# A change to a kernel

A Trainium2 kernel in Tile. Each change is traced through the code before it is run; then its result is given, and at the end why.

## The inputs

From the reference program:

~~~python
D_MODEL = 1024
BATCH = 1
SEQ = 256
DEPTH = 1
MEM_LEN = 256
MEM_HEADS = 4
MEM_HEAD_DIM = D_MODEL // MEM_HEADS
A_HEADS = 8
A_HEAD_DIM = 64
A_WIDTH = A_HEADS * A_HEAD_DIM
MOBA_BLOCK = 256
MOBA_TOPK = 3
B_HEADS = 4
B_QK_DIM = 64
B_V_DIM = 2 * B_QK_DIM
B_QK_WIDTH = B_HEADS * 2 * B_QK_DIM
B_WIDTH = B_HEADS * B_V_DIM
MIX_WIDTH = A_WIDTH + B_WIDTH
IN_WIDTH = 3 * A_WIDTH + 2 * B_QK_WIDTH + B_WIDTH
IN_SPLITS = [A_WIDTH, 2 * A_WIDTH, 3 * A_WIDTH, 3 * A_WIDTH + B_QK_WIDTH, 3 * A_WIDTH + 2 * B_QK_WIDTH]
N_ATT_HEADS = A_HEADS + B_HEADS
REL_BUCKETS = 32
REL_MAX_DIST = 128
D_FF = -(-8 * D_MODEL // (3 * 256)) * 256
Q_BLOCK = 128
EPS = 1e-6
NEG_INF = -1e30
DEPTH_2 = 2
HEAD_DIM = 64
ATTN_Q_HEADS = 8
ATTN_KV_HEADS = 2
ATTN_GROUP = ATTN_Q_HEADS // ATTN_KV_HEADS
WINDOW = 128
ATTN_BLOCK = 128
ROPE_THETA = 10000.0
ATTN_WIDTH = ATTN_Q_HEADS * HEAD_DIM
KV_WIDTH = ATTN_KV_HEADS * HEAD_DIM
CONV_WIDTH = D_MODEL // 2
SHORT_CONV_K = 3
GLA_HEADS = 4
def setup_inputs(seed=0):
    out = dict(first_inputs(seed))
    for name, value in second_inputs(seed + 1).items():
        if name != "x":
            out[name + "_2"] = value
    return out
def setup_inputs(seed=0):
    import zlib
    import numpy as np
    out = dict(_drawn_inputs(seed))
    spreads = {}
    factors = {'moba_out_g': 3.037,
     'diff_subln_g': 3.437,
     'cross_norm_g': 8.0,
     'mem_norm_g': 8.0,
     'ffn_norm_g': 3.022,
     'ffn_conv_b_2': 3.083,
     'ple_norm_2': 5.677,
     'hy_q_norm_2': 8.0,
     'hy_k_norm_2': 8.0,
     'gla_gate_bias_2': 2.961,
     'gla_o_norm_2': 3.019,
     'hy_sinks_2': 6.493}
    for name, (base, spread) in spreads.items():
        noise = np.random.default_rng([zlib.crc32(name.encode()), seed]).standard_normal(out[name].shape)
        drawn = base * np.exp(spread * noise) if base else spread * noise
        out[name] = __import__('jax').numpy.asarray(drawn.astype(out[name].dtype))
    for name, factor in factors.items():
        out[name] = (out[name] * factor).astype(out[name].dtype)
    return out
~~~

## The kernel

This version passes the check below. Parts that the changes do not touch are left out, as marked.

~~~python
import math
from contextlib import ExitStack
import numpy as np
import concourse.bass as bass
import concourse.tile as tile
from concourse import mybir
from concourse._compat import with_exitstack
F32 = mybir.dt.float32
F32R = mybir.dt.float32r
I32 = mybir.dt.int32
AF = mybir.ActivationFunctionType
ALU = mybir.AluOpType
# ... lines 13 to 15 left out
P = 128
D = 1024
S = 256
DFF = 2816
EPS = 1e-6
NEG = -1e30
LAMBDA_INIT = 0.8 - 0.6 * math.exp(-0.3 * 0)
MAGIC = 12582912.0
C1 = 6.28125
C2 = float(np.float32(2 * math.pi - C1))
C3 = float(np.float32(2 * math.pi - C1 - C2))
LEVELS = (64, 32, 16, 8, 4, 2, 1)
def _constants():
# ... lines 29 to 31 left out
    win = np.where(np.concatenate([t[None, :] > t[:, None], t[None, :] <= t[:, None]], 1), 0.0, NEG).astype(np.float32)
# ... lines 33 to 43 left out
    freq = (np.float32(10000.0) ** (-np.arange(0, 64, 2, dtype=np.float32) / np.float32(64))).astype(np.float32)
# ... lines 45 to 48 left out
def body(ctx: ExitStack, tc: tile.TileContext, a, out):
    nc = tc.nc
    const = ctx.enter_context(tc.tile_pool(name="const", bufs=1))
# ... lines 52 to 63 left out
    def T4(dt=F32):
        return s4.tile([P, 1024], dt, tag="s4", name=nm("a"))
    def T4k(dt=F32):
        return T4(dt).rearrange("p (k t) -> p k t", k=4)
    def T2(dt=F32):
        return t2.tile([P, 512], dt, tag="t2", name=nm("t"))
    def SM(n, tag):
        return sm.tile([P, n], F32, tag=tag, name=nm(tag))
    def BM():
        return ps.tile([P, 512], F32, tag="mm", name=nm("mm"))
    def BA():
        return pa.tile([P, 512], F32, tag="at", name=nm("at"))
    def BO():
        return po.tile([P, 512], F32, tag="ob", name=nm("ob"))
    def bc(ap, shape):
        return ap.to_broadcast(shape)
    small = nc.gpsimd.dma_start
    ident = const.tile([P, P], F32, name="ident")
    nc.sync.dma_start(ident, a["c_ident"])
    def vec(ap):
        return ap.rearrange("(k p) -> k p", p=P)
    def row_bcast(ap, n):
        return ap.rearrange("(o n) -> o n", o=1).to_broadcast([P, n])
    def columns(dst, aps, dma=small):
        raw, o = const.tile([P, P], F32, tag="rows", bufs=4, name=nm("rows")), 0
        for ap in aps:
            dma(raw[o:o + ap.shape[0], :], ap)
            o += ap.shape[0]
        def finish():
            b = BA()
            nc.tensor.transpose(b[:, :o], raw[:o, :], ident[:o, :o])
            nc.vector.tensor_copy(dst, b[:, :o])
        return finish
    gain = {}
    def gains(items, dma=small):
        tl = const.tile([P, sum(ap.shape[0] for _, ap in items)], F32, name=nm("gain"))
        o = 0
        for n, ap in items:
            gain[n] = tl[:, o:o + ap.shape[0]]
            o += ap.shape[0]
# ... lines 104 to 110 stand in the diff
    nc.sync.dma_start(xtok[0], xin[:, :, :512])
    gains([("mix", vec(a["mix_norm_g"][0]))], nc.sync.dma_start)()
    tri = const.tile([P, P], F32, name="tri")
    win = const.tile([P, S], F32, name="win")
    lvl = const.tile([P, len(LEVELS), 64], I32, name="lvl")
    gmoba = const.tile([P, 512], F32, name="gmoba")
    gsub = const.tile([P, P], F32, name="gsub")
    ggla = const.tile([P, 256], F32, name="ggla")
    gq = const.tile([P, 64], F32, name="gq")
    gk = const.tile([P, 64], F32, name="gk")
    FC = const.tile([P, 2, 4, 44], F32, name="FC")
    plan = []
    def plan_F(groups, k0s=(0, 4), nk=8):
        for k0 in k0s:
            for cols in groups:
                segs, o = [], 0
                for src, c0, wd in cols:
                    segs.append((src, k0, c0, wd, o))
                    o += wd
                plan.append((segs, min(4, nk - k0), o))
    def plan_T(src, c0, W, nk=8):
        plan_F([[(src, c0, W)]], range(0, nk, 4), nk)
    def plan_all():
# ... lines 134 to 137 left out
        def ffn(up, gate0, down):
            for j in range(0, DFF, 256):
                plan_F([[(gate0[0], gate0[1] + j, 256), (up[0], up[1] + j, 256)]])
            for half in range(2):
                plan_F([[(down, half * 512, 512)]], range(0, 22, 4), 22)
# ... lines 143 to 172 left out
    loads, copies, splits = [0], [0, 0], [0, 0]
    def load(part=None):
        c = loads[0]
        if c == len(plan):
            return
        segs, nk, W = plan[c]
# ... lines 179 to 182 left out
        for src, k0, c0, wd, o in segs:
            if part is not None:
                c0, wd, o = c0 + part * P, P, part * P
            nc.sync.dma_start(
                raws[c][:, :nk, o:o + wd],
                src[k0 * P:(k0 + nk) * P, c0:c0 + wd].rearrange("(k p) c -> p k c", p=P),
            )
    def split_first(f):
# ... lines 191 to 193 left out
        if f == 3:
            copies[0] = splits[0] = 1
            load()
    def step(at):
        c, k = at
        at[:] = [c, k + 1] if k + 1 < plan[c][1] else [c + 1, 0]
        return c, k, plan[c][2]
    def copy_next():
        if copies[0] < len(plan):
            c, k, W = step(copies)
            if k == 0:
                parts[c] = tuple(wp.tile([P, 4, 512], F32R, tag=g, name=nm(g)) for g in ("wh", "wl"))
            nc.scalar.copy(parts[c][0][:, k, :W], raws[c][:, k, :W])
    def split_next():
        if splits[0] < len(plan):
            if copies == splits:
                copy_next()
            c, k, W = step(splits)
            wh, wl = parts[c]
            nc.vector.tensor_sub(wl[:, k, :W], raws[c][:, k, :W], wh[:, k, :W])
            if splits[1] == 0:
                load()
    use = [0]
# ... lines 217 to 236 stand in the diff
    later = []
    def after(n, f):
        later.append([n, f])
    def quarter():
# ... lines 241 to 245 left out
    def flush():
        while later:
            quarter()
    side = []
    def tick():
        while side:
            try:
                next(side[0])
                return
            except StopIteration:
                side.pop(0)
# ... lines 257 to 263 stand in the diff
            if groups > 1 and k0 != k0s[0]:
                drain()
            kn = min(4, nk - k0)
            for g in range(groups):
                wh, wl = take()
                for f in range(4):
                    ahead(f)
                    b = f // 2
                    dst = banks[g][b][:, (f % 2) * S:(f % 2) * S + S]
                    for k in range(kn):
                        hi, lo = h[k0 + k]
                        for w, x in ((wh, hi), (wh, lo), (wl, hi)):
                            nc.tensor.matmul(dst, w[:, k, f * P:(f + 1) * P], x, start=n[g][b] == 0, stop=n[g][b] == tot - 1)
# ... lines 277 to 283 stand in the diff
        banks = [BM() for _ in range(2)]
        n, tot = [0, 0], nk * 3
        for k0 in range(0, nk, 4):
            kn = min(4, nk - k0)
            wh, wl = take()
            for t in range(2):
                for k in range(kn):
# ... lines 291 to 293 left out
                    for x, w in ((hi, wh), (hi, wl), (lo, wh)):
                        nc.tensor.matmul(banks[t][:, :W], x[:, t * P:(t + 1) * P], w[:, k, :W],
# ... lines 296 to 300 left out
        return banks
    def new_h():
        hs = []
        for _ in range(2):
# ... lines 305 to 307 left out
    def transposes(src, kp):
        b = v3(BA(), 2)
# ... lines 310 to 313 left out
    def trans_in(src, h, half, kp, gn):
        b, k0 = transposes(src, kp), half * 4 + kp * 2
        for j in range(2):
            nc.scalar.activation(h[k0 + j][0], b[:, j, :], AF.Copy, scale=gn[:, k0 + j:k0 + j + 1])
        for j in range(2):
            nc.vector.scalar_tensor_tensor(h[k0 + j][1], b[:, j, :], gn[:, k0 + j:k0 + j + 1], h[k0 + j][0], ALU.mult, ALU.subtract)
    def sumsq(src, ss, half):
        for t in range(2):
            junk = T2()
            nc.scalar.activation(junk, src[:, t, :], AF.Square, accum_out=ss[:, half * 2 + t:half * 2 + t + 1])
    def rsqrt_mean(ss, n, width, tag=None, r=None):
        v, q = SM(n, "v"), SM(n, "q")
        r = SM(n, tag) if r is None else r
# ... lines 327 to 338 left out
    def row_tile(tag="rbc"):
        return sm.tile([P, S], F32, tag=tag, bufs=2, name=nm(tag))
    def row_scale(r, rb):
        b = BA()
        for t in range(2):
            dg = T2()
            nc.vector.tensor_scalar(dg[:, :P], ident, r[:, t:t + 1], None, ALU.mult)
            nc.tensor.matmul(b[:, t * P:(t + 1) * P], ones, dg[:, :P], start=True, stop=True)
        nc.vector.tensor_copy(rb, b[:, :S])
    def squares(scale=None):
        acc, end = T2(), []
        def square(i):
            sq = acc if i == 0 else T2()
            if scale is None:
                nc.scalar.activation(v3(sq, 2), XT[:, 2 * i:2 * i + 2, :], AF.Square)
            else:
                for j in range(2):
                    k = 2 * i + j
                    nc.scalar.activation(sq[:, j * S:(j + 1) * S], XT[:, k, :], AF.Square, scale=scale[:, k:k + 1])
            if i == 3:
                end.append(sq)
            elif i:
                nc.vector.tensor_add(acc, acc, sq)
                if i == 2:
                    nc.vector.tensor_add(acc[:, :S], acc[:, :S], acc[:, S:])
        def total():
            b = BA()
            for t in range(2):
                for i, z in enumerate((acc[:, :S], end[0][:, :S], end[0][:, S:])):
                    nc.tensor.matmul(b[:, t:t + 1], z[:, t * P:(t + 1) * P], ones[:, :1], start=i == 0, stop=i == 2)
            return b[:, :2]
        return square, total
    def add_in(i, bank):
        xs = XT[:, 2 * i:2 * i + 2, :].rearrange("p k t -> p (k t)")
        nc.vector.tensor_add(xs, bank, xs)
    def split_x(h, i, g):
        for k in (2 * i, 2 * i + 1):
            hi, lo = h[k]
            nc.scalar.activation(hi, XT[:, k, :], AF.Copy, scale=g[:, k:k + 1])
# ... lines 378 to 385 stand in the diff
            for half in range(2):
                group_F(h, 1, range(0, nk, 4), nk, done=lambda i, b: done(half * 2 + i, b))
    def norm_hook(g):
        h = new_h()
        square, total = squares()
        def hook(i):
# ... lines 392 to 398 stand in the diff
            after(at[1], lambda: row_scale(rs, rbc))
        return rs, rbc
    def v3(b, n):
        return b.rearrange("p (j t) -> p j t", j=n)
    def rb2(rb, n=2):
        return rb.unsqueeze(1).to_broadcast([P, n, S])
# ... lines 405 to 412 left out
    tab = const.tile([64, 12], F32, name="tab")
    nc.gpsimd.memset(tab[32:33], NEG)
    oneh, lamr = T2(), T2()
    small(tab[:32], a["rel_bias_table"])
    small(oneh[:33, :384], a["c_onehot"])
    small(lamr[:, :256], row_bcast(a["diff_lambda"][0].rearrange("a b -> (a b)"), 256))
    rs, rbc = SM(2, "rs"), row_tile()
# ... lines 420 to 426 left out
    def start():
# ... lines 428 to 432 left out
        for _ in range(4):
            split_next()
        for half in range(2):
            sumsq(xtok[half], ss, half)
        s = SM(2, "ssum")
# ... lines 438 to 444 stand in the diff
        yield
        lambdas()
    side.append(start())
    bias = []
    def bias_rows():
        rb_ps = BA()
        nc.tensor.matmul(rb_ps[:12, :384], tab[:33, :], oneh[:33, :384], start=True, stop=True)
        rrow = T2()
        nc.vector.tensor_scalar(rrow[:12, :384], rb_ps[:12, :384], 8.0, None, ALU.mult)
        for g in range(3):
            skew = dr.tile([4, P, 384], F32, name=nm("skew"))
            small(skew, rrow[4 * g:4 * g + 4, :384].unsqueeze(1).to_broadcast([4, P, 384]))
            bias.append(T4k())
            small(bias[g], bass.AP(skew.tensor, skew.offset + 127, [[383, P], [P * 384, 4], [1, S]]))
    small(gmoba, row_bcast(a["moba_out_g"][0], 512))
    small(gsub, row_bcast(a["diff_subln_g"][0], P))
    more_gains = gains([("mem", vec(a["mem_norm_g"][0])), ("cross", vec(a["cross_norm_g"][0])), ("ffn", vec(a["ffn_norm_g"][0])),
           ("fin", vec(a["final_norm_g"]))]
          + [(f"{k}{i}", vec(a[f"{k}_norm_2"][i])) for i in range(2) for k in ("mix", "ffn", "ple")]
          + [("hyc", a["hy_conv_w_2"][0].rearrange("t (k p) -> (t k) p", p=P))])
    def scaled(dst, bank, rb, n, scale=None):
        if scale is None:
# ... lines 467 to 475 stand in the diff
        o = T4()[:, :2 * W].rearrange("p (t w) -> p t w", t=2)
        for t in range(2):
            nc.scalar.activation(o[:, t, :], banks[t][:, :W], AF.Copy, scale=r[:, t:t + 1])
        return o
    def half_rows(tl, hd):
        return tl[(hd % 2) * 64:(hd % 2) * 64 + 64, hd // 2, :]
    def scores(t, heads, qf, kf, bf, init, nmx, sums):
        n = S if t else P
# ... lines 484 to 486 left out
        for h0 in range(0, len(heads), per):
            hs = heads[h0:h0 + per]
            b = BA()
# ... lines 490 to 492 left out
            lg = T2()
            for j, hd in enumerate(hs):
                nc.vector.tensor_tensor_reduce(
                    lg[:, j * n:(j + 1) * n], b[:, j * n:(j + 1) * n], bf(hd)[:, S - n:], -0.125,
                    init(hd), ALU.add, ALU.min, nmx[:, hd:hd + 1])
            for j, hd in enumerate(hs):
                nc.scalar.activation(lg[:, j * n:(j + 1) * n], lg[:, j * n:(j + 1) * n], AF.Exp, scale=-1.0,
                                     bias=nmx[:, hd:hd + 1], accum_out=sums[:, hd:hd + 1])
                outs[hd] = lg[:, j * n:(j + 1) * n]
        return outs
    def probs_T(t, probs):
# ... lines 504 to 506 left out
        for h0 in range(0, len(heads), per):
            hs = heads[h0:h0 + per]
            b = BA()
# ... lines 510 to 513 left out
            pt, n = T2(), len(hs) * nb * P
# ... lines 515 to 566 left out
    def head_norm(o3, nh, width, extra, tag):
        s = SM(nh, tag + "s")
        for i in range(nh):
            junk = T2()
            nc.scalar.activation(junk[:, :width], o3[:, i, :], AF.Square, accum_out=s[:, i:i + 1])
        r = rsqrt_mean(s, nh, width, tag)
        if extra != 1.0:
            nc.vector.tensor_scalar(r, r, extra, None, ALU.mult)
        return r
    nlam = const.tile([P, 1], F32, name="nlam")
    def lambdas():
        lv = lamr[:, :256].rearrange("p (a b c) -> p a b c", a=2, b=2)
        lp = lamr[:, 256:384].rearrange("p (a c) -> p a c", a=2)
        nc.vector.tensor_mul(lp, lv[:, :, 0, :], lv[:, :, 1, :])
        lsum = SM(2, "lsum")
# ... lines 582 to 588 stand in the diff
    mixA = (T4k(F32R), T4k(F32R))
    def moba_post(t, st, ob):
        nmx, sums, rc = st
        nc.vector.reciprocal(rc, sums)
        o = T2()
        nc.vector.tensor_mul(o.rearrange("p (h d) -> p h d", h=8), v3(ob, 8), bc(rc.unsqueeze(2), [P, 8, 64]))
        junk, s1 = T2(), SM(1, "s1")
        nc.scalar.activation(junk, o, AF.Square, accum_out=s1)
        r1 = rsqrt_mean(s1, 1, 512, "r1")
        nc.vector.scalar_tensor_tensor(o, o, r1, gmoba, ALU.mult, ALU.mult)
        return o
    side.append(attend(
        lambda t, hs, st: scores(t, hs, lambda x: half_rows(qa, x), lambda x: half_rows(ka, x),
# ... lines 602 to 612 stand in the diff
            for kp in range(2):
                trans_in(memt[half], hm, half, kp, gain["mem"])
                yield
            sumsq(memt[half], ssm, half)
# ... lines 617 to 621 left out
        row_scale(rsm, rbm)
    side.append(memory())
    vb = proj_T(h, 512, rs)
    drain()
    mixB = (T4k(F32R), T4k(F32R))
    def diff_mid(t, hs, e, st):
# ... lines 628 to 631 left out
        for hd in range(a0 // 2, (a0 + n) // 2):
            m0, m1 = 2 * hd, 2 * hd + 1
            nc.vector.tensor_scalar(e[m1], e[m1], rc[:, m1:m1 + 1], nlam, ALU.mult, ALU.mult)
            nc.vector.scalar_tensor_tensor(e[m0], e[m0], rc[:, m0:m0 + 1], e[m1], ALU.mult, ALU.add)
            pd[hd] = e[m0]
        return pd
    def diff_post(t, st, ob):
        o3 = v3(ob, 4)
        r4 = head_norm(o3, 4, P, 1.0 - LAMBDA_INIT, "r4")
        o = T2()
        nc.vector.tensor_mul(v3(o, 4), o3, bc(r4.unsqueeze(2), [P, 4, P]))
        nc.vector.tensor_mul(v3(o, 4), v3(o, 4), bc(gsub.unsqueeze(1), [P, 4, P]))
        return o
    side.append(attend(
# ... lines 646 to 652 stand in the diff
    h, total, hook = norm_hook(gain["cross"])
    residual(mix, 8, hook)
    rs, rbc = norm_rest(total)
    oc = [(T4k(F32R), T4k(F32R)) for _ in range(2)]
    def cross(c, q):
        nmx, sums, rc = SM(4, "cn"), SM(4, "cs"), SM(4, "cr")
        def score(hd):
            sb = v3(BA(), 2)
            for t in range(2):
                for k in range(2):
                    nc.tensor.matmul(sb[:, t, :], q[:, 2 * hd + k, t * P:(t + 1) * P], KT[c][:, 2 * hd + k, :],
                                     start=k == 0, stop=k == 1)
            nc.vector.tensor_reduce(nmx[:, 2 * hd:2 * hd + 2], sb, AX.X, ALU.max, negate=True)
            pr = T2()
            for t in range(2):
                i = 2 * hd + t
                nc.scalar.activation(pr[:, t * S:(t + 1) * S], sb[:, t, :], AF.Exp, bias=nmx[:, i:i + 1],
# ... lines 670 to 672 left out
        def norm(hd, pr):
            for t in range(2):
                i = 2 * hd + t
                nc.vector.tensor_scalar(pr[:, t * S:(t + 1) * S], pr[:, t * S:(t + 1) * S], rc[:, i:i + 1], None, ALU.mult)
        def pT(pr):
            b = BA()
# ... lines 679 to 681 left out
            pt = T2()
            nc.scalar.copy(pt, b)
            return pt
        def pv(hd, pt):
            ob = v3(BA(), 2)
            for k in range(2):
                for s in range(2):
                    nc.tensor.matmul(ob[:, k, :], V[c][:, s, hd * S + k * P:hd * S + (k + 1) * P], pt[:, s * S:(s + 1) * S],
# ... lines 690 to 699 left out
        norm(1, p1)
        yield
        pv(0, p0)
        p1 = pT(p1)
# ... lines 704 to 710 stand in the diff
    h, total, hook = norm_hook(gain["ffn"])
    residual(och, 8, hook)
    rs, rbc = norm_rest(total)
    def new_gu():
        tiles = [(T4k(F32R), T4k(F32R)) for _ in range(6)]
        return tiles, [(tiles[k // 4][0][:, k % 4, :], tiles[k // 4][1][:, k % 4, :]) for k in range(22)]
    def put_pair(p, tiles, j):
        hi, lo = tiles[j // 4]
        k = j % 4
        split(v3(p, 2), hi[:, k:k + 2, :], lo[:, k:k + 2, :])
# ... lines 721 to 727 stand in the diff
            else:
                u = T2()
# ... lines 730 to 736 stand in the diff
    square, total2 = squares(gain["fin"])
    def hook_both(i):
        hook(i)
        square(i)
    residual(gu, 22, hook_both)
    rt, rbc = SM(2, "rt"), row_tile()
    def norm_twice():
        rs, rs2, rq, rbf = SM(2, "rs"), SM(2, "rs2"), SM(2, "rq"), row_tile("rbm")
        def stats():
            rsqrt_mean(total(), 2, D, r=rs)
            b = total2()
            nc.vector.tensor_mul(rq, rs, rs)
            nc.vector.tensor_mul(rq, rq, b)
            rsqrt_mean(rq, 2, D, r=rs2)
            nc.vector.tensor_mul(rt, rs, rs2)
        def scale(k):
# ... lines 753 to 806 stand in the diff
    bk = group_T(h, 256)
    for t in range(2):
        nc.scalar.activation(qr[t][:, 512:640], bk[t][:, :P], AF.Copy, scale=rt[:, t:t + 1])
        nc.scalar.activation(vs[:, t, :], bk[t][:, P:2 * P], AF.Copy, scale=rt[:, t:t + 1])
    qT = T4k()
    kT = T2().rearrange("p (k t) -> p k t", k=2)
    def rotate():
        rots = []
        for t in range(2):
            q3 = qr[t].rearrange("p (h d) -> p h d", h=10)
            rot = T4()[:, :640]
# ... lines 818 to 831 stand in the diff
                nc.vector.tensor_mul(tmp, q, sb_)
                nc.vector.tensor_tensor(o, o, tmp, op)
            kd = T2()[:, :256].rearrange("p (v u d) -> p v u d", v=2, u=2)
            for u in range(2):
                nc.vector.tensor_copy(kd[:, :, u, :], r3[:, 8:10, :])
            rots.append((rot, kd))
            yield
        for t in range(2):
            rot, kd = rots[t]
            b = v3(BA(), 4)
# ... lines 842 to 844 left out
            b = BA()[:, :S].rearrange("p (k t) -> p k t", k=2)
# ... lines 846 to 849 left out
    def swa_post(t, st, ob):
        nmx, sums, rc = st
        es = SM(8, "es")
        nc.vector.tensor_add(es, sink, nmx)
        nc.scalar.activation(es, es, AF.Exp)
        nc.vector.tensor_add(es, es, sums)
        nc.vector.reciprocal(rc, es)
        o = T2()
# ... lines 858 to 861 left out
    side.append(rotate())
    side.append(attend(
        lambda t, hs, st: scores(t, hs, lambda x: half_rows(qT, x),
                                 lambda x: kT[(x % 2) * 64:(x % 2) * 64 + 64, x // 4, :],
                                 lambda x: win, lambda x: nsink[:, x:x + 1], st[0], st[1]),
        lambda t, hs, e, st: {x: e[x] for x in hs},
        lambda x, s: vs[:, s, (x // 4) * 64:(x // 4) * 64 + 64], 64, swa_post, mixA))
    pt0 = T2().rearrange("p (t d) -> p t d", t=2)
    small(pt0, a["p_2"][0, 0].rearrange("(t p) d -> p t d", p=P))
    cc = proj_F(h, rbc)
    cx = proj_F(h, rbc)
    nc.vector.tensor_mul(cc, cc, cx)
    cy = cx
    for k in range(4):
        wc = [gain["hyc"][:, 4 * i + k:4 * i + k + 1] for i in range(3)]
        nc.scalar.activation(cy[:, k, :], cc[:, k, :], AF.Copy, scale=wc[2])
        nc.vector.scalar_tensor_tensor(cy[:, k, 1:], cc[:, k, :S - 1], wc[1], cy[:, k, 1:], ALU.mult, ALU.add)
        nc.vector.scalar_tensor_tensor(cy[:, k, 2:], cc[:, k, :S - 2], wc[0], cy[:, k, 2:], ALU.mult, ALU.add)
    nc.vector.tensor_mul(cy, cy, rb2(rbc, 4))
    def conv_out(b, bank):
        c2 = cy[:, 2 * b:2 * b + 2, :]
        nc.vector.tensor_mul(c2, v3(bank, 2), c2)
        split(c2, mixB[0][:, 2 * b:2 * b + 2, :], mixB[1][:, 2 * b:2 * b + 2, :])
    group_F(h, done=conv_out)
    mix = [(tl[0][:, k, :], tl[1][:, k, :]) for tl in (mixA, mixB) for k in range(4)]
    def ple_prep(pt):
        hi, lo = T2(F32R).rearrange("p (k t) -> p k t", k=2), T2(F32R).rearrange("p (k t) -> p k t", k=2)
        b = v3(BA(), 2)
# ... lines 890 to 894 left out
    def ple_proj(i, h):
        pp = [T4(), T4()]
        for c in range(2):
            banks = group_F(h, 1, (0,), 2)[0] if i == 0 else group_T(h, 512, 2)
            for t in range(2):
                nc.scalar.copy(pp[c][:, t * 512:(t + 1) * 512] if i == 0 else pp[t][:, c * 512:(c + 1) * 512], banks[t])
        return pp
    def conv_ffn(i, mixh, pt, order, nxt_gain):
        ph = ple_prep(pt)
        g = gain[f"ffn{i}"]
        h, total, hook = norm_hook(g)
# ... lines 906 to 912 stand in the diff
            if k % 4 == 0:
                hn.append((T4k(F32R), T4k(F32R)))
            xn = T2()
            for j in range(2):
                nc.vector.scalar_tensor_tensor(xn[:, j * S:(j + 1) * S], XT[:, k + j, :], g[:, k + j:k + j + 1],
# ... lines 918 to 924 stand in the diff
            if j == 2:
                h = [(hi[:, k, :], lo[:, k, :]) for hi, lo in hn for k in range(4)]
            def conv(b, bank, j=j, cv=cv):
                if j == 0:
                    zs = T2()
                    scaled(v3(zs, 2), bank, rbc, 2)
                    bank = zs
                for q in range(2):
                    f = j + q + 22 * b
                    sl = slice(q * S, (q + 1) * S)
                    nc.scalar.activation(cv[b][:, sl], bank[:, sl], AF.Identity, scale=FC[:, i, 2, f:f + 1], bias=FC[:, i, 3, f:f + 1])
                for q in range(2):
                    f = j + q + 22 * b
                    z, y = bank[:, q * S:(q + 1) * S], cv[b][:, q * S:(q + 1) * S]
                    nc.vector.scalar_tensor_tensor(y[:, 1:], z[:, :S - 1], FC[:, i, 1, f:f + 1], y[:, 1:], ALU.mult, ALU.add)
                    nc.vector.scalar_tensor_tensor(y[:, 2:], z[:, :S - 2], FC[:, i, 0, f:f + 1], y[:, 2:], ALU.mult, ALU.add)
                if b == 0:
                    after(1, lambda: nc.scalar.activation(cv[0], cv[0], AF.Gelu))
# ... lines 943 to 949 stand in the diff
        rs, rbc = norm_rest(total, nxt_gain is not None)
        if nxt_gain is not None:
            h2, total2, hook2 = norm_hook(nxt_gain)
            def done(b, bank):
                g = T2()
                scaled(v3(g, 2), bank, rbc, 2)
                nc.scalar.activation(g, g, AF.Sigmoid)
                nc.vector.tensor_mul(g, g, pp[b // 2][:, (b % 2) * 512:(b % 2) * 512 + 512])
# ... lines 958 to 964 stand in the diff
            for t in range(2):
                for c in range(2):
                    b = v3(BA(), 4)
# ... lines 968 to 971 left out
        side.append(back())
        for c0, W in ((0, 512), (512, 256), (768, 256)):
            banks = group_T(h, W)
            drain()
            for t in range(2):
                g = T2()[:, :W]
                xs = xo[t][:, c0:c0 + W]
                nc.scalar.activation(g, banks[t][:, :W], AF.Sigmoid, scale=rs[:, t:t + 1])
# ... lines 980 to 982 left out
    h, total = conv_ffn(0, mix, pt0, (4, 0), gain["mix1"])
    rs, rbc = norm_rest(total)
    small(tri, a["c_tri"])
    small(ggla, row_bcast(a["gla_o_norm_2"][0], 256))
    small(lvl, a["c_lvl"])
    gub = T2()
    small(gub[:16, :], a["gla_w_gate_up_2"][0])
    small(gub[16:17, :], a["gla_gate_bias_2"])
    gw = a["gla_w_in_2"][0]
    glr = T2()[:, :S]
    nc.gpsimd.memset(glr[:32], 1.0)
    def thin(dt=F32):
        return T2(dt)[:, :128].rearrange("p (k c) -> p k c", k=8)
# ... lines 996 to 1008 stand in the diff
        for t in range(2):
            z = BA()
            nc.tensor.matmul(z, glr[:17, t * P:(t + 1) * P], gub[:17, :], start=True, stop=True)
            e = T2()
            nc.scalar.activation(e, z, AF.Abs)
            nc.scalar.activation(e, e, AF.Exp, scale=-1.0)
# ... lines 1015 to 1027 stand in the diff
            for hd in range(4):
# ... lines 1029 to 1034 stand in the diff
    St, Sx = [T2(), T2()], T2()
    def halves(tl, w):
        v = tl.rearrange("p k t -> p (k t)").rearrange("p (n u w) -> p n u w", u=2, w=w)
        return v[:, :, 0, :], v[:, :, 1, :]
    def second(ap, w):
        return ap.rearrange("p h (n u w) -> p h n u w", u=2, w=w)[:, :, :, 1, :]
    def level(w):
        E = T4k()
        g0, g1 = halves(gT, w)
        e0, e1 = halves(E, w)
        n = 512 // w
        mid = bc(g0[:, :, w - 1:w], [P, n, w])
        nc.vector.tensor_sub(e0, mid, g0)
        if w == 128:
            nc.scalar.activation(e0, e0, AF.Exp)
            nc.scalar.activation(e1, g1, AF.Exp)
# ... lines 1051 to 1059 stand in the diff
            for hd in range(4):
                z = (E[:, hd, :P], E[:, hd, P:]) if t is None else (E[:, hd, t * P:(t + 1) * P],) * 2
                nc.tensor.matmul(b[:, hd, :], z[0], z[1], start=True, stop=True)
            if t is None:
                nc.scalar.copy(v3(Sx, 4), b)
                continue
            m = lvl[:, LEVELS.index(w), :].rearrange("p (n w) -> p n w", w=w)
            nc.vector.copy_predicated(second(v3(St[t], 4), w), m.unsqueeze(1).to_broadcast([P, 4, 64 // w, w]), second(b, w))
    def intra():
        for t in range(2):
            b = v3(BA(), 4)
# ... lines 1071 to 1085 stand in the diff
    def outputs(c):
        ys = []
        for t in (1, 0):
            ob = v3(BA(), 2)
# ... lines 1090 to 1095 left out
            y = T2()
            for j in range(2):
                nc.vector.scalar_tensor_tensor(y[:, j * 256:(j + 1) * 256], ob[:, j, :], r2[:, j:j + 1],
                                               so[t][:, c * 512 + j * 256:c * 512 + (j + 1) * 256], ALU.mult, ALU.mult)
            ys.append((t, y))
# ... lines 1101 to 1104 left out
    side.append(intra())
    pt1 = T2().rearrange("p (t d) -> p t d", t=2)
    small(pt1, a["p_2"][1, 0].rearrange("(t p) d -> p t d", p=P))
    vv = [proj_T(h, 512, rs) for _ in range(2)]
    for c in range(2):
        banks = group_T(h, 512)
        for t in range(2):
            sl = so[t][:, c * 512:(c + 1) * 512]
            nc.scalar.activation(sl, banks[t], AF.Silu, scale=rs[:, t:t + 1])
            nc.vector.tensor_mul(v3(sl, 2), v3(sl, 2), bc(ggla.unsqueeze(1), [P, 2, 256]))
        side.append(outputs(c))
    while len(side) > 1:
# ... lines 1117 to 1125 left out
_INS = [
    "x", "mem", "mix_norm_g", "w_in", "moba_out_g", "diff_lambda", "diff_subln_g", "w_out", "rel_bias_table",
# ... lines 1128 to 1133 left out
def kernel(**inputs):
# ... lines 1135 to 1140 left out
    for name, arr in host.items():
        arrays[f"in_{name}_dram"] = arr
        aps[name] = nc.dram_tensor(f"in_{name}_dram", arr.shape, mybir.dt.from_np(arr.dtype), kind="ExternalInput").ap()
# ... lines 1144 to 1148 left out
~~~

## The check

Each version is built for the chip and then run in the instruction-level simulator with its race detector on. The run must end, and the outputs must be finite and agree with the reference within bounds. A version can fail by a data race, a semaphore race, a deadlock, NaN or inf, wrong values, a read of memory that it has not written, or a refusal by the build. The simulator fills memory that was never written with NaN and refuses most reads of bytes that still belong to an earlier tile. Tile gives a tile its slot at its first write; tiles of one tag take their slots in the order in which the code first writes them, while other ready work may be reordered; a deadlock over slots is found when the kernel is built. The race detector takes semaphore waits and drains, with what follows from them, as order. Queue order serves between TensorE's matmuls and transposes, except in the row-tile case below; on another engine it does not order a compute instruction's write after an earlier compute instruction's read, whatever the distance. It also counts as data races, when nothing orders them, two engines on one PSUM bank and 32-partition quadrant, reads included; two matmuls from different row tiles of one tiling mode into one bank and quadrant; and two Pool instructions in which different Q7 cores both read or both write the same 16 partitions, the cores being counted from each operand's start partition. A wait on an engine's compute instruction covers its earlier compute instructions. Most reads of SBUF or PSUM bytes last written under another tensor's name are refused, padding included.

## Change 1, to the kernel above

~~~diff
--- before.py
+++ after.py
@@ -104,7 +104,10 @@
         return columns(tl, [ap for _, ap in items], dma)
     ones = const.tile([P, P], F32, name="ones")
     nc.gpsimd.memset(ones, 1.0)
-    nc.scalar.activation(const.tile([P, 1], F32, name="warm"), ones[:, :1], AF.Square)
+    warm = const.tile([P, 1], F32, name="warm")
+    def table(func):
+        nc.scalar.activation(warm, ones[:, :1], func)
+    table(AF.Sqrt)
     XT = const.tile([P, 8, S], F32, name="XT")
     xin = a["x"][0].rearrange("(t p) d -> p t d", p=P)
     xtok = [T4().rearrange("p (t d) -> p t d", t=2) for _ in range(2)]
@@ -217,20 +220,20 @@
     def take():
         use[0] += 1
         return parts[use[0] - 1]
+    lag = [0.0]
+    def ease(n):
+        lag[0] = min(lag[0] + n, 5)
     def ahead(q):
         i = use[0] - 1
         if i == 0:
             return
-        lead = min(4 + i, 8)
-        c, k = i + lead // 4, lead % 4
-        if c < len(plan):
-            k += (q + 1) * plan[c][1] // 4
-            if k > plan[c][1]:
-                c, k = c + 1, k - plan[c][1]
-            while splits < [c, k] and splits[0] < min(i + 3, len(plan)) and splits != [c + 1, 0]:
-                split_next()
-                if copies == splits and splits[1]:
-                    copy_next()
+        cum = [sum(x[1] for x in plan[:c]) for c in (i + 2, i + 3)]
+        goal = cum[0] + (q + 1) * (cum[1] - cum[0]) // 4 - max(4 - i, 0) - int(lag[0])
+        lag[0] = max(lag[0] - 0.34, 0)
+        while sum(x[1] for x in plan[:splits[0]]) + splits[1] < goal:
+            split_next()
+            if copies == splits and splits[1]:
+                copy_next()
     def split(src, hi, lo):
         nc.scalar.copy(hi, src)
         nc.vector.tensor_sub(lo, src, hi)
@@ -257,7 +260,7 @@
     def drain():
         while side:
             tick()
-    def group_F(h, groups=1, k0s=(0, 4), nk=8, done=None):
+    def group_F(h, groups=1, k0s=(0, 4), nk=8, done=None, late=0):
         banks = [[BM() for _ in range(2)] for _ in range(groups)]
         n, tot = [[0, 0] for _ in range(groups)], nk * 6
         for k0 in k0s:
@@ -277,7 +280,10 @@
                             n[g][b] += 1
                     quarter()
                     if f % 2 and done and k0 == k0s[-1]:
-                        done(2 * g + b, banks[g][b])
+                        if late:
+                            after(late, lambda i=2 * g + b, bank=banks[g][b]: done(i, bank))
+                        else:
+                            done(2 * g + b, banks[g][b])
                     tick()
         return banks
     def group_T(h, W, nk=8):
@@ -378,8 +384,11 @@
             nc.vector.scalar_tensor_tensor(lo, XT[:, k, :], g[:, k:k + 1], hi, ALU.mult, ALU.subtract)
     def residual(h, nk, then, order=(0, 4)):
         def done(i, bank):
+            ease(1 if nk == 8 else 2)
             add_in(i, bank)
             then(i)
+            if i == 1:
+                table(AF.Sqrt)
         if nk == 8:
             group_F(h, 2, order, nk, done=done)
         else:
@@ -392,7 +401,7 @@
             split_x(h, i, g)
             square(i)
         return h, total, hook
-    def norm_rest(total, rows=True, at=(4, 6)):
+    def norm_rest(total, rows=True, at=(4, 7)):
         rs, rbc = SM(2, "rs"), row_tile() if rows else None
         after(at[0], lambda: rsqrt_mean(total(), 2, D, r=rs))
         if rows:
@@ -438,7 +447,10 @@
         nc.vector.tensor_add(s, ss[:, 0:2], ss[:, 2:4])
         rsqrt_mean(s, 2, D, r=rs)
         yield
+        yield
+        yield
         row_scale(rs, rbc)
+        yield
         bias_rows()
         yield
         more_gains()
@@ -467,9 +479,9 @@
             nc.vector.tensor_mul(dst, v3(bank, n), rb2(rb, n))
         else:
             nc.vector.scalar_tensor_tensor(dst, v3(bank, n), scale, rb2(rb, n), ALU.mult, ALU.mult)
-    def proj_F(h, rb, scale=None):
+    def proj_F(h, rb, scale=None, late=0):
         o = T4k()
-        group_F(h, done=lambda b, bank: scaled(o[:, 2 * b:2 * b + 2, :], bank, rb, 2, scale))
+        group_F(h, done=lambda b, bank: scaled(o[:, 2 * b:2 * b + 2, :], bank, rb, 2, scale), late=late)
         return o
     def proj_T(h, W, r):
         banks = group_T(h, W)
@@ -582,7 +594,7 @@
         nc.vector.tensor_reduce(lsum, lp, AX.X, ALU.add)
         nc.scalar.activation(lsum, lsum, AF.Exp)
         nc.vector.scalar_tensor_tensor(nlam, lsum[:, 1:2], -LAMBDA_INIT, lsum[:, 0:1], ALU.add, ALU.subtract)
-    qa = proj_F(h, rbc)
+    qa = proj_F(h, rbc, late=2)
     ka = proj_F(h, rbc)
     va = proj_T(h, 512, rs)
     drain()
@@ -602,11 +614,11 @@
                                  lambda x: bias[x // 4][:, x % 4, :], lambda x: 3e38, st[0], st[1]),
         lambda t, hs, e, st: {x: e[x] for x in hs},
         lambda x, s: va[:, s, x * 64:(x + 1) * 64], 64, moba_post, mixA))
+    memt = [T4().rearrange("p (t d) -> p t d", t=2) for _ in range(2)]
+    for half in range(2):
+        small(memt[half], a["mem"][0].rearrange("(t p) d -> p t d", p=P)[:, :, half * 512:(half + 1) * 512])
     qb = proj_F(h, rbc)
     kb = proj_F(h, rbc)
-    memt = [T4().rearrange("p (t d) -> p t d", t=2) for _ in range(2)]
-    for half in range(2):
-        nc.sync.dma_start(memt[half], a["mem"][0].rearrange("(t p) d -> p t d", p=P)[:, :, half * 512:(half + 1) * 512])
     hm, ssm, rsm, rbm = new_h(), SM(4, "ssm"), SM(2, "rsm"), row_tile("rbm")
     def memory():
         for half in range(2):
@@ -646,7 +658,7 @@
         lambda t, hs, st: scores(t, hs, lambda x: half_rows(qb, x), lambda x: half_rows(kb, x),
                                  lambda x: bias[2][:, x // 2, :], lambda x: 3e38, st[0], st[1]),
         diff_mid, lambda x, s: vb[:, s, x * P:(x + 1) * P], P, diff_post, mixB))
-    KT = [proj_F(hm, rbm) for _ in range(2)]
+    KT = [proj_F(hm, rbm, late=0 if c else 2) for c in range(2)]
     V = [proj_T(hm, 512, rsm) for _ in range(2)]
     drain()
     mix = [(tl[0][:, k, :], tl[1][:, k, :]) for tl in (mixA, mixB) for k in range(4)]
@@ -704,7 +716,7 @@
         yield
         pv(1, p1)
     for c in range(2):
-        q = proj_F(h, rbc, 1.0 / 16.0)
+        q = proj_F(h, rbc, 1.0 / 16.0, late=0 if c else 2)
         drain()
         side.append(cross(c, q))
     och = [(tl[0][:, k, :], tl[1][:, k, :]) for tl in oc for k in range(4)]
@@ -721,7 +733,7 @@
     tiles, gu = new_gu()
     for j in range(0, 22, 2):
         g = T2()
-        def glu(b, bank):
+        def glu(b, bank, j=j, g=g):
             if b == 0:
                 scaled(v3(g, 2), bank, rbc, 2)
                 nc.scalar.activation(g, g, AF.Silu)
@@ -730,7 +742,48 @@
                 scaled(v3(u, 2), bank, rbc, 2)
                 nc.vector.tensor_mul(u, u, g)
                 put_pair(u, tiles, j)
-        group_F(h, done=glu)
+        group_F(h, done=glu, late=0 if j else 2)
+    small(win, a["c_win"])
+    pos_i = const.tile([P, 2], I32, name="pos_i")
+    small(pos_i, a["positions_2"][0].rearrange("(t p) -> p t", p=P))
+    freq = const.tile([P, 32], F32, name="freq")
+    small(freq, a["c_freq"].to_broadcast([P, 32]))
+    small(gq, row_bcast(a["hy_q_norm_2"][0], 64))
+    small(gk, row_bcast(a["hy_k_norm_2"][0], 64))
+    sink = const.tile([P, 8], F32, name="sink")
+    small(sink, row_bcast(a["hy_sinks_2"][0], 8))
+    pos = const.tile([P, 2], F32, name="pos")
+    nsink = const.tile([P, 8], F32, name="nsink")
+    halfpi = const.tile([P, 1], F32, name="halfpi")
+    nc.gpsimd.memset(halfpi, math.pi / 2)
+    cosn = const.tile([P, 2, 32], F32, name="cosn")
+    sinn = const.tile([P, 2, 32], F32, name="sinn")
+    taps = []
+    for i in range(2):
+        fv = FC[:, i].rearrange("p a b -> p (a b)")
+        tp = a["ffn_conv_w_2"][i].rearrange("t (k p) -> (t k) p", p=P)
+        taps.append(columns(fv[:, :88], [tp[:88]]))
+        taps.append(columns(fv[:, 88:], [tp[88:], vec(a["ffn_conv_b_2"][i])]))
+    def tables():
+        for f in taps:
+            f()
+            yield
+        rtmp = T2()
+        ang, rnd = (rtmp[:, 64 * i:64 * i + 64].rearrange("p (t f) -> p t f", t=2) for i in range(2))
+        nc.vector.tensor_scalar(nsink, sink, -1.0, None, ALU.mult)
+        nc.vector.tensor_copy(pos, pos_i)
+        for t in range(2):
+            nc.vector.tensor_scalar(ang[:, t, :], freq, pos[:, t:t + 1], None, ALU.mult)
+        nc.vector.tensor_scalar(rnd, ang, 1.0 / (2 * math.pi), MAGIC, ALU.mult, ALU.add)
+        nc.vector.tensor_scalar(rnd, rnd, -MAGIC, None, ALU.add)
+        yield
+        for c in (C1, C2, C3):
+            nc.vector.scalar_tensor_tensor(ang, rnd, -c, ang, ALU.mult, ALU.add)
+        nc.vector.tensor_scalar(ang, ang, math.pi, -math.pi, ALU.min, ALU.max)
+        nc.scalar.activation(sinn, ang, AF.Sin)
+        nc.scalar.activation(ang, ang, AF.Abs)
+        nc.scalar.activation(cosn, ang, AF.Sin, scale=-1.0, bias=halfpi)
+    side.append(tables())
     gcomb = const.tile([P, 8], F32, name="gcomb")
     nc.vector.tensor_mul(gcomb, gain["fin"], gain["mix0"])
     h, total, hook = norm_hook(gcomb)
@@ -753,54 +806,12 @@
             nc.vector.scalar_tensor_tensor(XT[:, k, :], XT[:, k, :], gain["fin"][:, k:k + 1], rbf, ALU.mult, ALU.mult)
         after(4, stats)
         after(7, lambda: row_scale(rt, rbc))
-        after(9, lambda: row_scale(rs, rbf))
+        after(30, lambda: row_scale(rs, rbf))
         for k in range(8):
-            after(11 + k, lambda k=k: scale(k))
+            after(32 + k, lambda k=k: scale(k))
     norm_twice()
-    small(win, a["c_win"])
-    pos_i = const.tile([P, 2], I32, name="pos_i")
-    small(pos_i, a["positions_2"][0].rearrange("(t p) -> p t", p=P))
-    freq = const.tile([P, 32], F32, name="freq")
-    small(freq, a["c_freq"].to_broadcast([P, 32]))
-    small(gq, row_bcast(a["hy_q_norm_2"][0], 64))
-    small(gk, row_bcast(a["hy_k_norm_2"][0], 64))
-    sink = const.tile([P, 8], F32, name="sink")
-    small(sink, row_bcast(a["hy_sinks_2"][0], 8))
-    pos = const.tile([P, 2], F32, name="pos")
-    nsink = const.tile([P, 8], F32, name="nsink")
-    halfpi = const.tile([P, 1], F32, name="halfpi")
-    nc.gpsimd.memset(halfpi, math.pi / 2)
-    cosn = const.tile([P, 2, 32], F32, name="cosn")
-    sinn = const.tile([P, 2, 32], F32, name="sinn")
-    taps = []
-    for i in range(2):
-        fv = FC[:, i].rearrange("p a b -> p (a b)")
-        tp = a["ffn_conv_w_2"][i].rearrange("t (k p) -> (t k) p", p=P)
-        taps.append(columns(fv[:, :88], [tp[:88]]))
-        taps.append(columns(fv[:, 88:], [tp[88:], vec(a["ffn_conv_b_2"][i])]))
-    def rope_tables():
-        rtmp = T2()
-        ang, rnd = (rtmp[:, 64 * i:64 * i + 64].rearrange("p (t f) -> p t f", t=2) for i in range(2))
-        nc.vector.tensor_scalar(nsink, sink, -1.0, None, ALU.mult)
-        nc.vector.tensor_copy(pos, pos_i)
-        for t in range(2):
-            nc.vector.tensor_scalar(ang[:, t, :], freq, pos[:, t:t + 1], None, ALU.mult)
-        nc.vector.tensor_scalar(rnd, ang, 1.0 / (2 * math.pi), MAGIC, ALU.mult, ALU.add)
-        nc.vector.tensor_scalar(rnd, rnd, -MAGIC, None, ALU.add)
-        for c in (C1, C2, C3):
-            nc.vector.scalar_tensor_tensor(ang, rnd, -c, ang, ALU.mult, ALU.add)
-        nc.vector.tensor_scalar(ang, ang, math.pi, -math.pi, ALU.min, ALU.max)
-        nc.scalar.activation(sinn, ang, AF.Sin)
-        nc.scalar.activation(ang, ang, AF.Abs)
-        nc.scalar.activation(cosn, ang, AF.Sin, scale=-1.0, bias=halfpi)
     qr = [T4()[:, :640] for _ in range(2)]
     vs = T2()[:, :256].rearrange("p (t d) -> p t d", t=2)
-    def tables():
-        for f in taps:
-            f()
-            yield
-        rope_tables()
-    side.append(tables())
     bq = group_T(h, 512)
     for t in range(2):
         nc.scalar.activation(qr[t][:, :512], bq[t], AF.Copy, scale=rt[:, t:t + 1])
@@ -818,14 +829,18 @@
             nc.scalar.activation(rot, qr[t], AF.Square)
             s10 = SM(10, "s10")
             nc.vector.tensor_reduce(s10, rot.rearrange("p (h d) -> p h d", h=10), AX.X, ALU.add)
+            yield
             r10 = rsqrt_mean(s10, 10, 64, "r10")
+            yield
             nc.vector.tensor_mul(q3, q3, bc(r10.unsqueeze(2), [P, 10, 64]))
+            yield
             nc.vector.tensor_mul(q3[:, :8], q3[:, :8], bc(gq.unsqueeze(1), [P, 8, 64]))
             nc.vector.tensor_mul(q3[:, 8:], q3[:, 8:], bc(gk.unsqueeze(1), [P, 2, 64]))
             r3 = rot.rearrange("p (h d) -> p h d", h=10)
             cb_, sb_ = bc(cosn[:, t:t + 1, :], [P, 10, 32]), bc(sinn[:, t:t + 1, :], [P, 10, 32])
             x1, x2 = q3[:, :, :32], q3[:, :, 32:]
             for u, (p, q, op) in enumerate(((x1, x2, ALU.subtract), (x2, x1, ALU.add))):
+                yield
                 tmp = T2()[:, :320].rearrange("p (h d) -> p h d", h=10)
                 o = r3[:, :, u * 32:u * 32 + 32]
                 nc.vector.tensor_mul(o, p, cb_)
@@ -906,7 +921,7 @@
         residual(mixh, 8, hook, order)
         drain()
         flush()
-        rs, rbc = norm_rest(total, at=(8, 10))
+        rs, rbc = norm_rest(total, at=(8, 11))
         pp = ple_proj(i, ph)
         hn = []
         def normed(k):
@@ -918,7 +933,7 @@
                                                rbc, ALU.mult, ALU.mult)
             split(v3(xn, 2), *(tl[:, k % 4:k % 4 + 2, :] for tl in hn[k // 4]))
         for k in range(0, 8, 2):
-            after(3 + k // 2, lambda k=k: normed(k))
+            after(4 + k // 2, lambda k=k: normed(k))
         tiles, gu = new_gu()
         for j in range(0, 22, 2):
             cv = [T2(), T2()]
@@ -943,7 +958,7 @@
                 else:
                     nc.vector.tensor_mul(cv[1], cv[1], cv[0])
                     after(1, lambda: put_pair(cv[1], tiles, j))
-            group_F(h, done=conv)
+            group_F(h, done=conv, late=0 if j else 2)
         flush()
         h, total, hook = norm_hook(gain[f"ple{i}"])
         residual(gu, 22, hook)
@@ -958,7 +973,7 @@
                 add_in(b, g)
                 hook2(b)
             for c in range(2):
-                group_F(h, done=lambda b, bank: done(2 * c + b, bank))
+                group_F(h, done=lambda b, bank, c=c: done(2 * c + b, bank), late=0 if c else 2)
             return h2, total2
         xo = [T4(), T4()]
         def back():
@@ -996,13 +1011,12 @@
     graw, gwh, gwl = thin(), thin(F32R), thin(F32R)
     small(graw, gw[:, 2048:2064].rearrange("(k p) c -> p k c", p=P))
     split(graw, gwh, gwl)
-    q = proj_F(h, rbc, 128 ** -0.5)
-    b = BM()
+    b = BA()
     for k in range(8):
         hi, lo = h[k]
         for i, (w, x) in enumerate(((gwh, hi), (gwh, lo), (gwl, hi))):
             nc.tensor.matmul(b[:16, :S], w[:, k, :], x, start=k == 0 and i == 0, stop=k == 7 and i == 2)
-    nc.vector.tensor_mul(glr[:16], b[:16, :S], rbc[:16])
+    after(7, lambda: nc.vector.tensor_mul(glr[:16], b[:16, :S], rbc[:16]))
     gT = T4k()
     def decays():
         la, zs = [], []
@@ -1015,13 +1029,15 @@
             zs.append((z, e))
         yield
         for z, e in zs:
-            lw, w1 = T2(), T2()
-            nc.scalar.activation(lw, e, AF.Ln, bias=1.0)
+            w1 = T2()
             nc.vector.tensor_scalar(w1, e, 1.0, None, ALU.add)
             nc.vector.scalar_tensor_tensor(w1, w1, -1.0, e, ALU.add, ALU.subtract)
             nc.vector.scalar_tensor_tensor(w1, z, 0.0, w1, ALU.min, ALU.add)
-            nc.vector.tensor_sub(lw, w1, lw)
-            la.append(lw)
+            nc.scalar.activation(e, e, AF.Ln, bias=1.0)
+            nc.vector.tensor_sub(w1, w1, e)
+            la.append(w1)
+            yield
+        table(AF.Exp)
         yield
         for t in range(2):
             b = v3(BA(), 4)
@@ -1029,6 +1045,7 @@
                 nc.tensor.matmul(b[:, hd, :], la[t][:, hd * P:(hd + 1) * P], tri, start=True, stop=True)
             nc.scalar.copy(gT[:, :, t * P:(t + 1) * P], b)
             yield
+    q = proj_F(h, rbc, 128 ** -0.5, late=2)
     side.append(decays())
     k_ = proj_F(h, rbc)
     drain()
@@ -1051,9 +1068,9 @@
         else:
             nc.vector.tensor_sub(e1, g1, mid)
             nc.scalar.activation(E, E, AF.Exp)
+        yield E
         nc.vector.tensor_mul(e0, e0, halves(k_, w)[0])
         nc.vector.tensor_mul(e1, e1, halves(q, w)[1])
-        return E
     def gram(w, E):
         for t in range(2) if w < 128 else (None,):
             b = v3(BA(), 4)
@@ -1071,15 +1088,20 @@
             for hd in range(4):
                 nc.tensor.matmul(b[:, hd, :], k_[:, hd, t * P:(t + 1) * P], q[:, hd, t * P:(t + 1) * P], start=True, stop=True)
             nc.vector.tensor_mul(v3(St[t], 4), b, bc(ident.unsqueeze(1), [P, 4, P]))
-        prev = None
-        for w in (128,) + LEVELS:
-            E = level(w)
-            if prev is not None:
-                gram(*prev)
-            prev = (w, E)
-            yield
-        gram(*prev)
-        yield
+        yield
+        ws, es = (128,) + LEVELS, []
+        for i in range(len(ws) + 2):
+            if i < len(ws):
+                lv = level(ws[i])
+                es.append((ws[i], next(lv), lv))
+                yield
+            if 0 < i <= len(ws):
+                for _ in es[i - 1][2]:
+                    pass
+                yield
+            if i > 1:
+                gram(*es[i - 2][:2])
+                yield
     so = [T4(), T4()]
     mixA = (T4k(F32R), T4k(F32R))
     mixB = (T4k(F32R), T4k(F32R))
~~~

### Trace

1. The diff in order.
- `warm` gets a name, and `table(func)` rewrites it on ScalarE.
- `ahead` is rewritten around a goal and `lag`; `ease` raises `lag`.
- `group_F` gets `late`, which puts `done` into `later`.
- `residual` calls `ease` and `table`; `norm_rest` moves the row scale to quarter 7.
- `start()` gains yields. `qa`, `KT[0]`, the first `q`, the first `glu`, the first `conv`, the first ple group and the GLA `q` use `late=2`.
- The `memt` loads move ahead of `qb` and to the Pool queue.
- The rope and tap tables move before `residual(gu, ...)`.
- `norm_twice` moves to quarters 30 and 32 to 39; `rotate` gains yields.
- The gate bank becomes a `BA`, with its multiply at quarter 7.
- `decays` reuses `e`; `level` becomes a generator, so three `E` tiles overlap.

2. `table` reads `ones[:, :1]`, written by the Pool memset, and writes `warm`. Nothing reads `warm`. Repeated writes are on one engine, and Tile tracks them. SBUF to SBUF on ScalarE is legal.

3. Can `ahead` leave a weight chunk unsplit when it is taken? Take i+1 needs everything up to `cum[0]`, the sum of `plan[:i+2]`. At q=3 the goal is `cum[0] + n - max(4-i,0) - int(lag)`.
- First trip, i=0, returns; `start()` does four `split_next()`, which is chunk 1. At i=1: 4-3 = 1 above `cum[0]`.
- Residual with nk 8: `ease(1)` after f=1 and f=3 of two groups. `lag` runs 1, .66, .32, 1.32, .98, .64, 1.64, 1.3, .96, 1.96. At q=3 the integer is at most 1, so even n=2 gives a goal above `cum[0]`.
- Residual with nk 22: `lag` is 2, 1.66, 1.32, then 3.32; the next take sees 3, 2, 2, 2. At q=3 that is n-2, which is at least 0. The following 20 aheads bring it to zero before the second half.
- End: the slices clip to the total, the goal never exceeds it, so the loop ends.
The cap of chunk i+2 equals the old one, so `wp` sees no extra live chunk. The cap of 5 is never reached at a deciding q.

4. `late` and the PSUM banks. With 8 quarters, bank 0's `done` enters `later` after quarter 6 and runs at 8; bank 1's enters after 8 and runs at quarter 2 of the next group. The next group first writes its two banks at quarters 1 and 3. Live: the old bank 1 and one or two new ones, at most three. `residual` opens `group_F(h, 2, ...)`, four `BM` tiles, so at least four slots exist. No slot cycle.

5. Is `rbc` written before its readers? `row_scale` runs at quarter 7. Each F-group straight after `norm_rest()` has `late=2`: cross `q` (c=0), `glu` j=0, ple c=0, GLA `q`; the reader is at quarter 8. In `conv_ffn` the times 11 and 4+k//2 move by one together, and `conv` for j=0 gets two quarters more. `normed(6)` runs at quarter 7, before the j=2 group reads `hn`.

6. `start()`: the four `split_next()` must precede take 1, which follows tick 4, so at most three yields precede that segment. The row scale then lies at tick 3+4 = 7 at the latest, and `qa`'s first `done` runs at quarter 8, after tick 7. That holds whatever the omitted lines contain.

7. Late bindings: `i=2 * g + b, bank=banks[g][b]` are defaults; `glu` binds `j=j, g=g`; `conv` has `j=j, cv=cv`; the ple lambda has `c=c`. `conv` may now call `after(1, ...)` from inside `quarter()`, whose body is left out. Gelu for j=0 falls at quarter 1 of the next group and the multiply at quarter 2, the right order if an entry appended during a quarter counts from the next one.

8. Does `cross(0, q)` read `q` too early? It is appended after `drain()`, and `drain` empties only `side`. Its first step runs after quarter 1 of the next group; `q[:, 2:4]` is written at quarter 2. `score(0)` reads chunks 0 and 1, already written. `score(1)` reads 2 and 3. The lines placing it relative to the first yield are left out, so this stays a small risk. `cross(1)` has `late=0`.

9. Moved tables: `side.append(tables())` comes after its DMAs and the `halfpi` memset, and `residual(gu, 22, ...)` gives many ticks before `rotate` or `conv` needs `cosn`, `nsink`, `FC`. The `rows` tag has 4 slots for four tap tiles; the earlier ones are finished in `start()`. `rtmp` crosses one yield, and the second segment reads only what the first wrote.

10. `norm_twice`: `rbf` is written at 30, read from 32; `scale(7)` is at 39. Three F-groups give 24 quarters; `group_T` must reach quarter 4 before `rt` is read, so two of them plausibly give at least 8 more. `residual` first does `add_in` at its tenth quarter, 24+8+10 = 42 or later. `XT` is scaled first.

11. Gate: `b` is held while `total()` and `row_scale` use `BA`, three banks at most. `row_scale` stands before the multiply in `later`, both at 7, and `decays` starts only in the next group. The lambda's `b` and `rbc` are not rebound before that. If `at` has only two slots, `row_scale` can take the one `total()` freed; the pool's size is left out.

12. `decays`: `w1` reads `e` before the in-place `Ln`, another engine, which Tile orders; the result `w1 - ln(1+e)` is the old one. `z` is read before its slot returns.

13. `level`: at i the exponentials of level i, the products of i-1, the gram of i-2. Last trips i=8 and 9 do the remaining products and grams. Three `E` with `gT`, `q`, `k_`, `h`, `vv`, `so` stay under the `conv_ffn` phase, where twelve `gu` tiles, the first two tiles of the ple `h` and `pp` coexist. `Sx` and the initial `St` are written before any masked copy. `memt` ahead of `qb` only takes its slots earlier, and both were live together before.

14. Weighing: no printed line fails. The riskiest new access is `score(1)` on the late half of the first cross `q`; `score(0)` is closed by the quarter-8 `done`, the other half only by a yield in omitted lines. Slot limits for `BA` come next. The forecast is that the version runs and agrees with the reference.

Verdict before the run: it passes the check (chance of passing: 80 in 100).

### Result

The version passed the check.

## Why change 1 passed

A near version read memory that it had not written, or went out of bounds:

~~~text
RuntimeError: Attempt to read data for sbuf tensor rbc909_8524 (id: 744) accessed memory that's potentially conflicting with
  - rbc554_4969 (line 346, id: 460)
~~~

From that version to this one:

~~~diff
--- before.py
+++ after.py
@@ -974,5 +974,5 @@
                 hook2(b)
             for c in range(2):
-                group_F(h, done=lambda b, bank: done(2 * c + b, bank))
+                group_F(h, done=lambda b, bank, c=c: done(2 * c + b, bank), late=0 if c else 2)
             return h2, total2
         xo = [T4(), T4()]
~~~

The place that the near version leaves open is the first ple group of `conv_ffn(0, ...)`. `def norm_rest(total, rows=True, at=(4, 7)):` puts the write of `rbc` by `row_scale` at quarter 7. With no delay, `group_F` calls `done(0, bank)` straight after quarter 6 (second `k0`, f=1), so `scaled(v3(g, 2), bank, rbc, 2)` would be traced one quarter before the write. Tile gives a tile its slot at its first write. The rule comes from the check as stated: most reads of bytes that still belong to an earlier tile are refused.

`late=0 if c else 2` moves that call to quarter 8, after the write. The near version differs only in this line, and its message shows `rbc909_8524` read over `rbc554_4969`. The `rbc` tag has `bufs=2`, so the pair is likely two users of one slot; the message does not name the reading instruction.

Before the change `at=(4, 6)` protected the line, because `row_scale` ran inside quarter 6, ahead of `done`.

`c=c` belongs with the delay: bank 1 of c=0 now runs at quarter 2 of the next group, when the loop's `c` is 1. An unbound `c` would then give 3 instead of 1 (not run).

On a chip. No chip run of this version is shown, and a pass in the simulator leaves that open.

The trace in hindsight. The forecast was right. Step 5 decided it: write at quarter 7, reader at 8, with the ple group listed; step 7 closes `c=c`. The `lag` series in step 3 and the 42 in step 10 recount correctly.

One false detail, harmless: step 9, "the earlier ones are finished in `start()`". The `mix` rows are finished at their own call, `gains([("mix", ...)], nc.sync.dma_start)()`; `more_gains` is the one in `start()`. Step 3 is also loose, harmlessly, in "before the second half": the take that sees 3, 2, 2, 2 is already the first of that half, and `lag` reaches zero within ten aheads of 3.32, well before that half's first `done`.

Steps 7 and 8 (quarter body, place of `score(1)`), 10 (`group_T` quarters), 11 (`BA` slots) and 13 (`memt` slots) rested on left-out lines or guesses. The pass settles these.

To carry over. When a change moves a tile's deferred first write to a later quarter, recount the first read in every group that directly follows, and bind loop variables in each callback that is now delayed.
